# A change to a kernel

A Trainium2 kernel in raw Bass for eight cores. Each change is traced through the code before it is run; then its result is given, and at the end why.

## The inputs

From the reference program:

~~~python
D_MODEL = 1024
BATCH = 8
SEQ = 4096
DEPTH = 4
GRID_W = 64
CTX_LEN = 256
D_FF = 2752
N_MOD = 9
EPS = 1e-6
D_FOURIER = D_MODEL // 2
FOURIER_CH = 128
FOURIER_GROUPS = D_FOURIER // FOURIER_CH
D_SGU = D_MODEL // 2
SGU_CH = 128
SGU_GROUPS = D_SGU // SGU_CH
CHUNK = 128
HEAD_DIM = 128
N_HEADS = D_MODEL // HEAD_DIM
N_KV_HEADS = 2
GROUP = N_HEADS // N_KV_HEADS
ROPE_AXIS_DIM = HEAD_DIM // 2
ROPE_THETA = 10000.0
Q_BLOCK = 128
def setup_inputs(seed: int = 0) -> dict:
    key = jax.random.key(seed)
    ks = jax.random.split(key, 24)
    n_even = (DEPTH + 1) // 2
    n_odd = DEPTH // 2
    def nrm(k, shape, fan_in, s=1.0):
        return s * jax.random.normal(k, shape, jnp.float32) * (fan_in ** -0.5)
    def gain(k, shape):
        return 1.0 + 0.05 * jax.random.normal(k, shape, jnp.float32)
    return {
        "x": jax.random.normal(ks[0], (BATCH, SEQ, D_MODEL), jnp.float32),
        "c": jax.random.normal(ks[1], (BATCH, D_MODEL), jnp.float32),
        "ctx": jax.random.normal(ks[2], (BATCH, CTX_LEN, D_MODEL), jnp.float32),
        "c_ctx": jax.random.normal(ks[3], (D_MODEL,), jnp.float32),
        "w_mod": nrm(ks[4], (DEPTH, D_MODEL, N_MOD * D_MODEL), D_MODEL, 0.5),
        "b_mod": 0.02 * jax.random.normal(ks[5], (DEPTH, N_MOD * D_MODEL), jnp.float32),
        "g_ffn1": gain(ks[6], (DEPTH, D_MODEL)),
        "w_ffn1_gu": nrm(ks[7], (DEPTH, D_MODEL, 2 * D_FF), D_MODEL),
        "w_ffn1_down": nrm(ks[8], (DEPTH, D_FF, D_MODEL), D_FF),
        "g_mix": gain(ks[9], (DEPTH, D_MODEL)),
        "g_ffn2": gain(ks[10], (DEPTH, D_MODEL)),
        "w_ffn2_gu": nrm(ks[11], (DEPTH, D_MODEL, 2 * D_FF), D_MODEL),
        "w_ffn2_down": nrm(ks[12], (DEPTH, D_FF, D_MODEL), D_FF),
        "g_final": gain(ks[13], (D_MODEL,)),
        "w_in_ab": nrm(ks[14], (n_even, D_MODEL, D_FOURIER + 2 * D_SGU), D_MODEL),
        "g_v": gain(ks[15], (n_even, SGU_GROUPS, SGU_CH)),
        "w_s": nrm(ks[16], (n_even, SGU_GROUPS, CHUNK, CHUNK), CHUNK, 0.5),
        "b_s": 1.0 + 0.02 * jax.random.normal(ks[17], (n_even, SGU_GROUPS, CHUNK), jnp.float32),
        "w_out_ab": nrm(ks[18], (n_even, D_FOURIER + D_SGU, D_MODEL), D_FOURIER + D_SGU),
        "w_qkv": nrm(ks[19], (n_odd, D_MODEL, (N_HEADS + 2 * N_KV_HEADS) * HEAD_DIM), D_MODEL),
        "g_q": gain(ks[20], (n_odd, HEAD_DIM)),
        "g_k": gain(ks[21], (n_odd, HEAD_DIM)),
        "w_o": nrm(ks[22], (n_odd, N_HEADS * HEAD_DIM, D_MODEL), N_HEADS * HEAD_DIM),
    }
~~~

## The kernel

This version passes the check below. Parts that the changes do not touch are left out, as marked.

~~~python
import numpy as np
from contextlib import ExitStack
import ml_dtypes
import concourse.bass as bass
import concourse.mybir as mybir
from concourse.bass_utils import run_bass_kernel_spmd
F32 = mybir.dt.float32
BF16 = mybir.dt.bfloat16
AF = mybir.ActivationFunctionType
ALU = mybir.AluOpType
AX = mybir.AxisListType
D = 1024
DFF = 2752
NMOD = 9
EPS = 1e-6
KC = 8
FCH = 22
GRID_W = 64
TC = 256
HD = 128
NH = 8
NKV = 2
class Res:
    __slots__ = ("w", "r")
    def __init__(self):
        self.w = None
        self.r = {}
def mkres(n):
    return [Res() for _ in range(n)]
# ... lines 30 to 32 left out
        self.cnt = 0
class Prog:
    def __init__(self, nc, es):
        self.nc = nc
        self.es = es
        self.eng = {}
        for name, e in (("pe", nc.tensor), ("act", nc.scalar), ("dve", nc.vector),
                        ("pool", nc.gpsimd), ("sp", nc.sync)):
            sem = es.enter_context(nc.semaphore("s_" + name))
            self.eng[name] = dict(e=e, sem=sem, cnt=0, seen={})
# ... lines 43 to 49 left out
    def tile(self, name, shape, dt, off, n, split=False):
        size = (2 if dt == BF16 else 4) * int(np.prod(shape[1:]))
        self.uid += 1
        t = self.nc.alloc_sbuf_tensor_at("%s_a%d" % (name, self.uid), shape, dt, offset=self.base + off)
        lo = self.base + off
        self.where[id(t)] = (t, lo, lo + size)
        res = mkres(n)
        for i, r in enumerate(res):
            if split:
                self._own(r, lo + i * size // n, lo + (i + 1) * size // n)
            else:
                self._own(r, lo, lo + size)
        return t, res, size
# ... lines 63 to 72 left out
    def chan(self, kind="sp"):
        lst = self.ch_kind.setdefault(kind, [])
        idx = self.ch_kidx.get(kind, 0)
        if idx == len(lst):
            sem = self.es.enter_context(self.nc.semaphore("c%s%d" % (kind, idx)))
            c = Chan(sem)
            lst.append(c)
            self.pool_ch.append(c)
        self.ch_kidx[kind] = idx + 1
        return lst[idx]
    def _wait(self, en, ev):
        sem, val, owner = ev
        if owner == en and en == "pe":
            return
        E = self.eng[en]
        k = id(sem)
        if E["seen"].get(k, 0) >= val:
            return
        E["e"].wait_ge(sem, val)
        E["seen"][k] = val
    def _deps(self, en, reads, writes):
# ... lines 94 to 106 left out
        for ev in evs.values():
            self._wait(en, ev)
# ... lines 109 to 116 left out
    def op(self, en, fn, reads=(), writes=()):
        self._deps(en, reads, writes)
        E = self.eng[en]
        ins = fn(E["e"])
        E["cnt"] += 1
        ins.then_inc(E["sem"], 1)
        ev = (E["sem"], E["cnt"], en)
        self._commit(ev, reads, writes)
        return ev
    def dma(self, en, ch, out, in_, reads=(), writes=()):
        self._deps(en, reads, writes)
        E = self.eng[en]
        if ch.cnt:
            self._wait(en, (ch.sem, ch.cnt, None))
        ins = E["e"].dma_start(out=out, in_=in_)
        ch.cnt += 16
        ins.then_inc(ch.sem, 16)
        ev = (ch.sem, ch.cnt, None)
        self._commit(ev, reads, writes)
        return ev
    def barrier(self):
        sp = self.eng["sp"]
        for name, E in self.eng.items():
            if name != "sp" and E["cnt"] > 0:
                self._wait("sp", (E["sem"], E["cnt"], name))
        for c in self.pool_ch:
            if c.cnt:
                self._wait("sp", (c.sem, c.cnt, None))
        sp["cnt"] += 1
        sp["e"].sem_inc(sp["sem"], 1)
        ev = (sp["sem"], sp["cnt"], "sp")
        for name in self.eng:
            if name != "sp":
                self._wait(name, ev)
        for name, E in self.eng.items():
            for n2, E2 in self.eng.items():
                E["seen"][id(E2["sem"])] = E2["cnt"]
            for c in self.pool_ch:
                E["seen"][id(c.sem)] = c.cnt
        self.ch_kidx = {}
class G:
    pass
class Seq:
# ... lines 160 to 163 left out
        self.nt = nt
        self.ntiles = T // nt
        self.half = [mkres(2) for _ in range(self.ntiles)]
    def tile_ap(self, i, c0=0, c1=KC):
        return self.ap[c0 * 128:c1 * 128, i * self.nt:(i + 1) * self.nt].rearrange(
            "(k p) t -> p k t", p=128)
_UID = [0]
SKIP = set()
def sb(es, nc, name, shape, dt):
# ... lines 173 to 324 stand in the diff
        P.op("act", lambda e, c=c, s=s: e.activation(out=sq[s][:, :nt], in_=xt[:, c, :nt], func=AF.Square),
             reads=[R_x[c]], writes=[R_sq[s]])
        P.op("pe", lambda e, c=c, s=s: e.matmul(g.ps[bank][:, :nt], lhsT=g.ones_dm[:, :], rhs=sq[s][:, :nt],
                                                start=(c == 0), stop=(c == KC - 1)),
             reads=[R_sq[s]], writes=[g.Rps[bank]])
    P.op("act", lambda e: e.activation(out=sd[:, :nt], in_=g.ps[bank][:, :nt], func=AF.Ln, bias=g.eps_t[:, 0:1],
                                       scale=1.0), reads=[g.Rps[bank]], writes=[R_sd])
    P.op("act", lambda e: e.activation(out=rstd[:, :nt], in_=sd[:, :nt], func=AF.Exp, scale=-0.5),
         reads=[R_sd], writes=[R_rstd])
def emit_modnorm(P, g, l, n, s, xt, R_x, nt, hT, hoff, R_h, W):
    emit_norm_stats(P, g, xt, R_x, nt, W["sq"], W["R_sq"], W["bank"], W["rstd"], W["R_rstd"], W["sd"], W["R_sd"])
    for c in range(KC):
        ts = c % 2
# ... lines 338 to 347 stand in the diff
    W["R_sq"] = mkres(2)
    W["t"] = [sb(es, nc, "nt%d" % i, [128, 512], F32) for i in range(2)]
    W["R_t"] = mkres(2)
# ... lines 351 to 356 left out
def final_phase(P, g, seq, dst):
    nc = P.nc
    L = g.L
    with ExitStack() as es:
        xt = [sb(es, nc, "fxt%d" % i, [128, KC, 512], F32) for i in range(2)]
        R_x = [mkres(KC) for _ in range(2)]
# ... lines 363 to 372 left out
        ch_o = [P.chan(), P.chan()]
        nt = seq.nt
        oc = 0
        for i in range(seq.ntiles):
            sx = i % 2
            yf, R_yf = yfs[sx], R_yfs[sx]
            rstd, R_rstd, sd, R_sd = rstds[sx], R_rstds[sx], sds[sx], R_sds[sx]
            P.dma("sp", ch_x[sx], xt[sx][:, :, :nt], seq.tile_ap(i), reads=seq.half[i], writes=R_x[sx])
            emit_norm_stats(P, g, xt[sx], R_x[sx], nt, sq, R_sq, 0, rstd, R_rstd, sd, R_sd)
# ... lines 382 to 388 stand in the diff
                for h in range(2):
                    q = qq * 2 + h
                    for c in range(KC):
                        bank = 1 + h * 2 + c // 4
                        P.op("pe", lambda e, c=c, q=q, bank=bank: e.transpose(
                            out=g.ps[bank][:, (c % 4) * 128:(c % 4 + 1) * 128], in_=yf[:, c, q * 128:(q + 1) * 128],
                            identity=g.ident[:, :]), reads=[R_yf[c]], writes=[g.Rps[bank]])
# ... lines 396 to 408 left out
        P.barrier()
# ... lines 410 to 422 left out
    sq, R_sq, bank = W["sq"], W["R_sq"], W["bank"]
# ... lines 424 to 432 left out
        def f(c=c):
            sq_op(c)
            if c >= 1:
                st_op(c - 1)
# ... lines 437 to 439 left out
def norm_fin(P, g, nt, W):
    bank = W["bank"]
    P.op("act", lambda e: e.activation(out=W["sd"][:, :nt], in_=g.ps[bank][:, :nt], func=AF.Ln, bias=g.eps_t[:, 0:1],
                                       scale=1.0), reads=[g.Rps[bank]], writes=[W["R_sd"]])
    P.op("act", lambda e: e.activation(out=W["rstd"][:, :nt], in_=W["sd"][:, :nt], func=AF.Exp, scale=-0.5),
         reads=[W["R_sd"]], writes=[W["R_rstd"]])
def norm_apply_thunks(P, g, l, n, s, xt, R_x, nt, hT, hoff, R_h, W):
    def f(c):
        ts = c % 2
# ... lines 449 to 462 stand in the diff
        for i in range(ns):
            tl = [(seqx, 2 * i, 0), (seqx, 2 * i + 1, 1)]
            if i == ns - 1 and seqc is not None:
                tl.append((seqc, 0, 2))
            supers.append((jb, tl))
    NS = len(supers)
    o = [0]
    def at(name, shape, dt, n, split=False):
        t, r, sz = P.tile("f_" + name, shape, dt, o[0], n, split)
        o[0] += sz
        return t, r
    act, _ = at("act", [128, FCH, 1024], BF16, 1)
# ... lines 475 to 478 left out
    hT, _ = at("hT", [128, KC, 1024], BF16, 1)
    R_h = [mkres(KC) for _ in range(3)]
# ... lines 481 to 484 left out
    xt, R_x = [], []
# ... lines 486 to 504 left out
    rstd, R_rstd = at("rstd", [128, 512], F32, 1)
    R_rstd = R_rstd[0]
    actc, R_actc = at("actc", [128, FCH * 256], BF16, 1)
    R_actc = R_actc[0]
    hTc, _ = at("hTc", [128, KC, 256], BF16, 1)
    for r in R_h[2]:
        P.inherit(r, hTc)
    xc = actc[:, 0:4096].bitcast(F32).rearrange("p (k t) -> p k t", k=KC)
    actcv = actc[:, :].rearrange("p (f t) -> p f t", f=FCH)
    W = dict(sq=sq, R_sq=R_sq, t=sg, R_t=R_sg, rstd=rstd, R_rstd=R_rstd, sd=rstd, R_sd=R_rstd, bank=0)
    ch_x = [[P.chan(), P.chan()] for _ in range(3)]
    ch_st = [[P.chan(), P.chan()] for _ in range(3)]
# ... lines 517 to 523 stand in the diff
            return
        wts = jobs[supers[q // FCH][0]][2]
        l_ = jobs[supers[q // FCH][0]][0]
# ... lines 527 to 533 left out
        l_, n_, wts = jobs[jb][:3]
        P.dma("pool", ch_wd[q], wd[:, q, :, :], wts[2][l_, q, :, :].rearrange("p (f d) -> p f d", f=FCH),
              writes=[R_wd[q]])
    def load_half(tile, slot, hf):
        seq, ti, kind = tile
        c0 = hf * 4
        P.dma("sp", ch_x[slot][hf], xt[slot][:, c0:c0 + 4, :seq.nt], seq.tile_ap(ti, c0, c0 + 4),
              reads=[seq.half[ti][hf]], writes=R_x[slot][c0:c0 + 4])
    def store_half(tile, slot, hf):
        seq, ti, kind = tile
        c0 = hf * 4
        P.dma("sp", ch_st[slot][hf], seq.tile_ap(ti, c0, c0 + 4), xt[slot][:, c0:c0 + 4, :seq.nt],
                   reads=R_x[slot][c0:c0 + 4], writes=[seq.half[ti][hf]])
# ... lines 547 to 551 left out
        seq, ti, kind = tile
        l_, n_ = jobs[jb][:2]
        x_, Rx_ = src_of(tile, slot)
        nt = seq.nt
        hh, off = h_of(kind)
# ... lines 557 to 580 left out
        seq, ti, kind = tile
        nt = seq.nt
# ... lines 583 to 587 left out
        hh, off = h_of(kind)
# ... lines 589 to 603 left out
    def phase_b(tile, slot, jb, side, mid=None):
        seq, ti, kind = tile
        l_, n_ = jobs[jb][:2]
        nt = seq.nt
        side = sorted(side, key=lambda x: x[0])
        pos = 0
        si = 0
        for dch in range(KC):
            ob = 5 + st["o"] % 2
            st["o"] += 1
            for f in range(FCH):
# ... lines 615 to 623 left out
                while si < len(side) and side[si][0] <= pos:
                    side[si][1]()
                    si += 1
# ... lines 627 to 633 stand in the diff
                    mid(dch // 4)
        while si < len(side):
            side[si][1]()
# ... lines 637 to 646 stand in the diff
        for _, f in sorted(norm_side(supers[0][1][i], i, 0, 0, 2, 40, 1), key=lambda x: x[0]):
            f()
    pend_wd = [(0, q) for q in range(4)]
    cur = [0, 1, 2]
# ... lines 651 to 656 stand in the diff
        hasc = len(tl) == 3
        s0, s1, s2 = cur
        if hasc and si == 0:
# ... lines 660 to 690 stand in the diff
            side0 = norm_side(nx[1][0], s2, nx[0], 40 if hasc else 8, 10, 140 if hasc else 120, 4)
            if len(nx[1]) == 3:
                side1 = norm_side(nx[1][2], None, nx[0], 2, 4, 44, 3)
# ... lines 694 to 704 stand in the diff
    nc = P.nc
    j = l // 2
    T = seqx.T
    nh = T // 256
    ntx = seqx.ntiles
    with ExitStack() as es:
# ... lines 711 to 713 left out
        brow = sb(es, nc, "e_brow", [1, 512], F32)
# ... lines 715 to 723 left out
        chw = P.chan("pool")
        chs = P.chan()
# ... lines 726 to 772 left out
            def load(i):
                seq, ti, kind = tiles[i]
                P.dma("sp", ch_x[i % 2], xt[i % 2][:, :, :seq.nt], seq.tile_ap(ti), reads=seq.half[ti], writes=R_x[i % 2])
# ... lines 776 to 871 left out
        P.barrier()
        wout = sb(es, nc, "e_wout", [128, KC, D], BF16)
        R_w = Res()
        chw = P.chan("pool")
# ... lines 876 to 954 left out
            P.dma("sp", ch_x[i % 2], xt[i % 2][:, :, :seq.nt], seq.tile_ap(ti), reads=seq.half[ti], writes=R_x[i % 2])
# ... lines 956 to 975 left out
        P.barrier()
        es4.close()
        xt = [sb(es, nc, "e_xt%d" % i, [128, KC, 512], F32) for i in range(2)]
        R_x = [mkres(KC) for _ in range(2)]
# ... lines 980 to 983 left out
        for i, (seq, ti) in enumerate(ptiles):
# ... lines 985 to 988 left out
            for dch in range(KC):
                ob = 7 if dch % 2 == 0 else 0
                for k in range(KC):
                    src, R = (fT, R_f[seq.s][k]) if k < 4 else (sgu, R_sgu[rs])
                    P.op("pe", lambda e: e.matmul(
                        g.ps[ob][:, :nt], lhsT=wout[:, k, dch * 128:(dch + 1) * 128], rhs=src[:, k % 4, col:col + nt],
                        start=(k == 0), stop=(k == KC - 1)), reads=[R_w, R], writes=[g.Rps[ob]])
# ... lines 996 to 1002 stand in the diff
        P.barrier()
def odd_mixer(P, g, l, seqx, seqc, last):
    nc = P.nc
    j = l // 2
    T = seqx.T
# ... lines 1008 to 1010 left out
    with ExitStack() as es:
# ... lines 1012 to 1017 left out
        with ExitStack() as es2:
# ... lines 1019 to 1048 left out
                return hs
            def head_finish(gcol, hs, nt, rope, sx, dst_ap, Rdst):
                bank = 2 + hs
                P.op("act", lambda e: e.activation(out=hsq[hs][:, :nt], in_=g.ps[bank][:, :nt], func=AF.Square),
# ... lines 1053 to 1063 stand in the diff
                rbank = 6 + hs
                if rope:
                    P.op("pe", lambda e: e.matmul(g.ps[rbank][:, :nt], lhsT=g.rotm[:, :], rhs=t1b[hs][:, :nt],
                                                  start=True, stop=True), reads=[R_t1b[hs]], writes=[g.Rps[rbank]])
# ... lines 1068 to 1092 left out
                P.dma("sp", ch_x, xt[:, :, :nt], seq.tile_ap(ti), reads=seq.half[ti], writes=R_x)
# ... lines 1094 to 1114 left out
        P.barrier()
        with ExitStack() as es2:
# ... lines 1117 to 1144 left out
                P.dma("sp", ch_x[sx], xt[sx][:, :, :seq.nt], seq.tile_ap(ti), reads=seq.half[ti], writes=R_x[sx])
# ... lines 1146 to 1245 left out
            def proj_out(idx, dch):
                seq, ti = qtiles[idx]
                nt = seq.nt
                sx = idx % 2
# ... lines 1250 to 1256 stand in the diff
                        load_x(idx + 2)
            pend = []
            def proj_thunks(idx):
# ... lines 1260 to 1306 left out
        P.barrier()
def build_program(T, L=4, debug_stream=False):
    nc = bass.Bass("TRN2", target_bir_lowering=False)
    g = G()
    g.L = L
    n_even = (L + 1) // 2
    n_odd = max(L // 2, 1)
    def din(name, shape, dt=F32):
# ... lines 1315 to 1328 stand in the diff
                din("w_ffn2_down", [L, 4, 128, FCH * 256]))
    g.d_win = din("w_in_ab", [n_even, D, 1536])
    g.d_gv = din("g_v", [n_even, 4, 128])
    g.d_ws = din("w_s", [n_even, 4, 128, 128])
# ... lines 1333 to 1340 stand in the diff
    g.d_dftc = din("k_dftc", [3, 128, 128])
    nbe = (T // 4 + 1 + EVB - 1) // EVB
    g.d_dfte = din("k_dfte", [nbe, 2, 128, T // 256, EVB], BF16)
# ... lines 1344 to 1352 left out
    with ExitStack() as es:
        P = Prog(nc, es)
        g.psum = es.enter_context(nc.psum_tensor("ps", [128, 8, 512], F32))
# ... lines 1356 to 1387 stand in the diff
            if even:
                if "even" not in SKIP:
                    even_mixer(P, g, l, seqx, seqc)
            else:
                if "odd" not in SKIP:
                    odd_mixer(P, g, l, seqx, seqc, last)
# ... lines 1394 to 1400 stand in the diff
            P.dma("sp", chd, dbg_c[:, :], cT[:, :], reads=[r for h in seqc.half for r in h], writes=[g.R_out])
        final_phase(P, g, seqx, y)
    return nc
# ... lines 1404 to 1418 left out
    cc, sc_ = dft(128, 128 ** -0.5)
# ... lines 1420 to 1429 left out
    c2, s2 = dft(TC, TC ** -0.5)
    k["k_dftctx"] = np.stack([c2.astype(np.float32), s2.astype(np.float32)]).astype(bf)
    rows = T // GRID_W
# ... lines 1433 to 1438 left out
    k["k_rope"] = np.stack([np.cos(full).T, np.sin(full).T]).astype(np.float32)
    return k
_CACHE = {}
# ... lines 1442 to 1462 stand in the diff
        gu = f(inputs[nm + "_gu"])[:L].reshape(L, KC, 128, 2, DFF)
        nf = FCH - 1
        shared[nm + "_gu"] = np.ascontiguousarray(
# ... lines 1466 to 1472 left out
    n_even = (L + 1) // 2
    n_odd = max(L // 2, 1)
    for nm in ("w_in_ab", "g_v", "w_s", "b_s", "w_out_ab"):
# ... lines 1476 to 1483 stand in the diff
    c = f(inputs["c"])
    maps = []
    for b in range(B):
# ... lines 1487 to 1493 stand in the diff
    x = np.asarray(inputs["x"])
    B, T, _ = x.shape
    L = 4
# ... lines 1497 to 1504 left out
~~~

## The check

Each version is built for the chip and then run in the instruction-level simulator with its race detector on. The run must end, and the outputs must be finite and agree with the reference within bounds. A version can fail by a data race, a semaphore race, a deadlock, NaN or inf, wrong values, a read of memory that it has not written, or a refusal by the build. The simulator fills memory that was never written with NaN and refuses most reads of bytes that still belong to an earlier tile.

## Change 1, to the kernel above

~~~diff
--- before.py
+++ after.py
@@ -173,152 +173,119 @@
     _UID[0] += 1
     return es.enter_context(nc.sbuf_tensor("%s_%d" % (name, _UID[0]), shape, dt))
 def prologue(P, g):
-    nc = P.nc
     L = g.L
-    R_c = Res()
-    P.op("dve", lambda e: e.memset(g.ones_dm[:, :], 1.0 / D), writes=[R_c])
-    P.op("dve", lambda e: e.memset(g.ones_hd[:, :], 1.0 / HD), writes=[R_c])
-    P.op("dve", lambda e: e.memset(g.ones_1[:, :], 1.0), writes=[R_c])
-    P.op("dve", lambda e: e.memset(g.one11[:, :], 1.0), writes=[R_c])
-    P.op("dve", lambda e: e.memset(g.ones_b[:, :], 1.0), writes=[R_c])
-    P.op("dve", lambda e: e.memset(g.ones_q[:, :], 0.0), writes=[R_c])
-    P.op("dve", lambda e: e.memset(g.ones_q[:, 0:1], 1.0), writes=[R_c])
-    ch = P.chan()
-    P.dma("sp", ch, g.ident[:, :], g.d_ident[:, :], writes=[R_c])
-    P.dma("sp", ch, g.rotm_f[:, :], g.d_rot[:, :], writes=[R_c])
-    P.dma("sp", ch, g.dftc_f[:, :, :], g.d_dftc.rearrange("a p n -> p a n"), writes=[R_c])
-    P.op("dve", lambda e: e.tensor_copy(out=g.rotm[:, :], in_=g.rotm_f[:, :]), reads=[R_c], writes=[R_c])
-    P.op("dve", lambda e: e.tensor_copy(out=g.dftc[:, :, :], in_=g.dftc_f[:, :, :]), reads=[R_c], writes=[R_c])
-    with ExitStack() as es:
-        crow = sb(es, nc, "crow", [1, 2, D], F32)
-        grow = sb(es, nc, "grow", [1, 3 * L + 1, D], F32)
-        qkrow = sb(es, nc, "qkrow", [1, 4, HD], F32)
-        brow = sb(es, nc, "brow", [1, NMOD * D], F32)
-        R_brow = Res()
-        ch_b = P.chan()
-        sc = sb(es, nc, "sc", [128, KC, 2], F32)
-        NP = 9
-        PW = NMOD * D // NP
-        wm = [sb(es, nc, "wm%d" % i, [128, KC, PW], BF16) for i in range(2)]
-        scb = sb(es, nc, "scb", [128, KC, 2], BF16)
-        R_rows = Res()
-        ch2 = P.chan()
-        P.dma("sp", ch2, crow[0:1, 0, :], g.d_c[0:1, :], writes=[R_rows])
-        P.dma("sp", ch2, crow[0:1, 1, :], g.d_cctx[0:1, :], writes=[R_rows])
-        for n, dt_ in enumerate((g.d_gffn1, g.d_gmix, g.d_gffn2)):
-            P.dma("sp", ch2, grow[0:1, n * L:(n + 1) * L, :], dt_[0:1, :, :], writes=[R_rows])
-        P.dma("sp", ch2, grow[0:1, 3 * L, :], g.d_gfinal[0:1, :], writes=[R_rows])
-        n_odd = max(L // 2, 1)
-        P.op("dve", lambda e: e.memset(qkrow[0:1, :, :], 1.0), writes=[R_rows])
-        P.dma("sp", ch2, qkrow[0:1, 0:n_odd, :], g.d_gq[0:1, :, :], writes=[R_rows])
-        P.dma("sp", ch2, qkrow[0:1, 2:2 + n_odd, :], g.d_gk[0:1, :, :], writes=[R_rows])
-        ps = g.ps
-        Rp = g.Rps
-        for k in range(KC):
-            for s in range(2):
-                P.op("pe", lambda e, k=k, s=s: e.matmul(ps[0][:, 2 * k + s:2 * k + s + 1],
-                                                       lhsT=crow[0:1, s, k * 128:(k + 1) * 128],
-                                                       rhs=g.one11[0:1, 0:1], start=True, stop=True),
-                     reads=[R_rows, R_c], writes=[Rp[0]])
-        R_sc = Res()
-        P.op("act", lambda e: e.activation(out=sc[:, :, :].rearrange("p k s -> p (k s)"), in_=ps[0][:, 0:16],
-                                           func=AF.Silu), reads=[Rp[0]], writes=[R_sc])
-        P.op("dve", lambda e: e.tensor_copy(out=scb[:, :, :], in_=sc[:, :, :]), reads=[R_sc], writes=[R_sc])
-        ng = 3 * L + 1
-        for n in range(ng):
-            for k in range(KC):
-                P.op("pe", lambda e, n=n, k=k: e.matmul(ps[1][:, n * KC + k:n * KC + k + 1],
-                                                       lhsT=grow[0:1, n, k * 128:(k + 1) * 128],
-                                                       rhs=g.one11[0:1, 0:1], start=True, stop=True),
-                     reads=[R_rows, R_c], writes=[Rp[1]])
-        for n in range(4):
-            P.op("pe", lambda e, n=n: e.matmul(ps[1][:, ng * KC + n:ng * KC + n + 1],
-                                               lhsT=qkrow[0:1, n, :], rhs=g.one11[0:1, 0:1],
-                                               start=True, stop=True),
-                 reads=[R_rows, R_c], writes=[Rp[1]])
-        P.op("dve", lambda e: e.tensor_copy(out=g.gT[:, :, :].rearrange("p n k -> p (n k)"),
-                                            in_=ps[1][:, 0:ng * KC]), reads=[Rp[1]], writes=[g.R_mods])
-        P.op("dve", lambda e: e.tensor_copy(out=g.gqk[:, 0:4], in_=ps[1][:, ng * KC:ng * KC + 4]),
-             reads=[Rp[1]], writes=[g.R_mods])
-        P.op("dve", lambda e: e.tensor_scalar(out=g.gqk[:, 4:6], in0=g.gqk[:, 0:2], scalar1=float(HD) ** -0.5,
-                                              scalar2=None, op0=ALU.mult), reads=[g.R_mods], writes=[g.R_mods])
-        R_wm = mkres(2)
-        chw = [P.chan("pool"), P.chan("pool")]
-        pi = 0
-        for l in range(L):
-            P.dma("sp", ch_b, brow[0:1, :], g.d_bmod[0:1, l, :], writes=[R_brow])
-            for pc in range(NP):
-                slot = pi % 2
-                P.dma("pool", chw[slot], wm[slot][:, :, :],
-                      g.d_wmod[l, :, pc * PW:(pc + 1) * PW].rearrange("(k p) n -> p k n", p=128),
-                      writes=[R_wm[slot]])
-                bank = 2 + slot
-                for cc in range(PW // 128):
-                    gc = pc * (PW // 128) + cc
-                    for k in range(KC):
-                        P.op("pe", lambda e, k=k, cc=cc, slot=slot, bank=bank: e.matmul(
-                            ps[bank][:, 2 * cc:2 * cc + 2], lhsT=wm[slot][:, k, cc * 128:(cc + 1) * 128],
-                            rhs=scb[:, k, :], start=(k == 0), stop=False),
-                            reads=[R_wm[slot], R_sc], writes=[Rp[bank]])
-                    P.op("pe", lambda e, cc=cc, gc=gc, l=l, bank=bank: e.matmul(
-                        ps[bank][:, 2 * cc:2 * cc + 2], lhsT=brow[0:1, gc * 128:(gc + 1) * 128],
-                        rhs=g.one11[0:1, 0:2], start=False, stop=True),
-                        reads=[R_brow, R_c], writes=[Rp[bank]])
-                nch = PW // 128
-                P.op("dve", lambda e, l=l, pc=pc, bank=bank, nch=nch: e.tensor_copy(
-                    out=g.mods[:, l, pc * nch:(pc + 1) * nch, :].rearrange("p c s -> p (c s)"),
-                    in_=ps[bank][:, 0:2 * nch]), reads=[Rp[bank]], writes=[g.R_mods])
-                pi += 1
-        for l in range(L):
-            for n in range(3):
-                sh_i, sc_i, gt_i = 3 * n, 3 * n + 1, 3 * n + 2
-                P.op("dve", lambda e, l=l, n=n, sc_i=sc_i: e.tensor_scalar(
-                    out=g.GS[:, l, n, :, :], in0=g.mods[:, l, sc_i * KC:(sc_i + 1) * KC, :], scalar1=1.0,
-                    scalar2=None, op0=ALU.add), reads=[g.R_mods], writes=[g.R_mods])
-                P.op("dve", lambda e, l=l, n=n: e.tensor_tensor(
-                    out=g.GS[:, l, n, :, :], in0=g.GS[:, l, n, :, :],
-                    in1=g.gT[:, n * L + l, :].unsqueeze(2).broadcast_to([128, KC, 2]), op=ALU.mult),
-                    reads=[g.R_mods], writes=[g.R_mods])
-                P.op("dve", lambda e, l=l, n=n, gt_i=gt_i: e.tensor_scalar(
-                    out=g.GT[:, l, n, :, :], in0=g.mods[:, l, gt_i * KC:(gt_i + 1) * KC, :],
-                    scalar1=(1.0 if n == 1 else 0.5), scalar2=None, op0=ALU.mult),
-                    reads=[g.R_mods], writes=[g.R_mods])
-        P.barrier()
+    Rc = Res()
+    nr = L * 9 * KC
+    nb = (nr + 127) // 128
+    n_odd = max(L // 2, 1)
+    ng = 3 * L + 1
+    o = [0]
+    def at(name, shape, dt, n=1, split=False):
+        t, r, sz = P.tile("p_" + name, shape, dt, o[0], n, split)
+        o[0] += sz
+        return t, r
+    rows, R_rows = at("rows", [128, 128], F32, 9)
+    brow, R_brow = at("brow", [128, nb, 128], F32, nb, True)
+    rotf, R_rot = at("rotf", [128, 128], F32)
+    dftf, R_df = at("dftf", [128, 3, 128], F32)
+    wm0, R_wm0 = at("wm0", [128, 3, KC, KC * 128], BF16, 3, True)
+    R_id = Res()
+    P.op("dve", lambda e: e.memset(rows[:, :], 0.0), writes=R_rows)
+    P.op("dve", lambda e: e.memset(brow[:, nb - 1, :], 0.0), writes=[R_brow[nb - 1]])
+    P.dma("sp", P.chan(), g.ident[:, :], g.d_ident[:, :], writes=[R_id])
+    for i in range(3):
+        P.dma("pool", P.chan("pool"), wm0[:, i, :, :], g.d_wmod[0, i * KC:(i + 1) * KC, :, :].rearrange("c p n -> p c n"),
+              writes=[R_wm0[i]])
+    r0 = 0
+    ri = 0
+    for src, cnt in ((g.d_c, KC), (g.d_cctx, KC), (g.d_gffn1, L * KC), (g.d_gmix, L * KC), (g.d_gffn2, L * KC),
+                     (g.d_gfinal, KC), (g.d_gq, n_odd), (g.d_gk, n_odd)):
+        if ri == 6:
+            rq = r0
+        if ri == 7:
+            r0 = rq + 2
+        P.dma("sp", P.chan(), rows[r0:r0 + cnt, :], src[:, :], reads=[], writes=[R_rows[ri]])
+        r0 += cnt
+        ri += 1
+    for b in range(nb):
+        w = min(128, nr - b * 128)
+        P.dma("sp", P.chan(), brow[0:w, b, :], g.d_bmod[b * 128:b * 128 + w, :], writes=[R_brow[b]])
+    P.dma("sp", P.chan(), rotf[:, :], g.d_rot[:, :], writes=R_rot)
+    P.dma("sp", P.chan(), dftf[:, :, :], g.d_dftc.rearrange("a p n -> p a n"), writes=R_df)
+    for t, v in ((g.ones_dm, 1.0 / D), (g.ones_hd, 1.0 / HD), (g.ones_b, 1.0), (g.ones_q, 0.0)):
+        P.op("dve", lambda e: e.memset(t[:, :], v), writes=[Rc])
+    P.op("dve", lambda e: e.memset(g.ones_q[:, 0:1], 1.0), writes=[Rc])
+    P.op("pe", lambda e: e.transpose(out=g.ps[5][:, 0:128], in_=rows[:, :], identity=g.ident[:, :]),
+         reads=R_rows + [R_id], writes=[g.Rps[5]])
+    P.op("act", lambda e: e.activation(out=g.scb[:, :, :], in_=g.ps[5][:, 0:16].rearrange("p (s k) -> p s k", s=2),
+                                       func=AF.Silu), reads=[g.Rps[5]], writes=[g.R_scb])
+    P.op("dve", lambda e: e.tensor_copy(out=g.gT[:, :, :].rearrange("p n k -> p (n k)"),
+                                        in_=g.ps[5][:, 16:16 + ng * KC]), reads=[g.Rps[5]], writes=[g.R_gT])
+    P.op("dve", lambda e: e.tensor_copy(out=g.gqk[:, 0:4], in_=g.ps[5][:, rq:rq + 4]), reads=[g.Rps[5]], writes=[g.R_gT])
+    P.op("dve", lambda e: e.tensor_scalar(out=g.gqk[:, 4:6], in0=g.gqk[:, 0:2], scalar1=float(HD) ** -0.5,
+                                          scalar2=None, op0=ALU.mult), reads=[g.R_gT], writes=[g.R_gT])
+    for b in range(nb):
+        P.op("pe", lambda e: e.transpose(out=g.ps[6][:, b * 128:(b + 1) * 128], in_=brow[:, b, :],
+                                         identity=g.ident[:, :]), reads=[R_brow[b], R_id], writes=[g.Rps[6]])
+    P.op("dve", lambda e: e.tensor_copy(out=g.bT[:, 0:nr], in_=g.ps[6][:, 0:nr]), reads=[g.Rps[6]], writes=[g.R_gT])
+    for ch in range(3 * KC):
+        mods_chunk(P, g, 0, ch, wm0[:, ch // KC, ch % KC, :], R_wm0[ch // KC])
+    P.op("dve", lambda e: e.tensor_copy(out=g.rotm[:, :], in_=rotf[:, :]), reads=R_rot, writes=[Rc])
+    P.op("dve", lambda e: e.tensor_copy(out=g.dftc[:, :, :], in_=dftf[:, :, :]), reads=R_df, writes=[Rc])
+    for en in ("pe", "act"):
+        P._wait(en, Rc.w)
+def mods_chunk(P, g, l, ch, wm, R_wm):
+    i = ch // KC
+    hb = i % 2
+    c0 = hb * 16 + (ch % KC) * 2
+    for k in range(KC):
+        P.op("pe", lambda e: e.matmul(g.ps[7][:, c0:c0 + 2], lhsT=wm[:, k * 128:(k + 1) * 128], rhs=g.scb[:, :, k],
+                                      start=(k == 0), stop=(k == KC - 1)), reads=[R_wm, g.R_scb], writes=[g.R_m7[hb]])
+    if ch % KC == KC - 1:
+        n = i // 3
+        Rm = g.R_m[l][n]
+        md = g.mods[:, l, i * KC:(i + 1) * KC, :]
+        P.op("dve", lambda e: e.tensor_tensor(
+            out=md, in0=g.ps[7][:, hb * 16:hb * 16 + 16].rearrange("p (c s) -> p c s", s=2),
+            in1=g.bT[:, l * 72 + i * KC:l * 72 + (i + 1) * KC].unsqueeze(2).broadcast_to([128, KC, 2]), op=ALU.add),
+            reads=[g.R_m7[hb], g.R_gT], writes=[Rm])
+        if i % 3 == 1:
+            P.op("dve", lambda e: e.scalar_tensor_tensor(
+                out=g.GS[:, l, n, :, :], in0=md, scalar=1.0,
+                in1=g.gT[:, n * g.L + l, :].unsqueeze(2).broadcast_to([128, KC, 2]), op0=ALU.add, op1=ALU.mult),
+                reads=[Rm, g.R_gT], writes=[Rm])
+        if i % 3 == 2:
+            P.op("dve", lambda e: e.tensor_scalar(
+                out=g.GT[:, l, n, :, :], in0=md, scalar1=(1.0 if n == 1 else 0.5), scalar2=None, op0=ALU.mult),
+                reads=[Rm], writes=[Rm])
+def mods_steps(P, g, items, off):
+    bufs, R, chs = [], [], []
+    for i in range(2):
+        t, r, sz = P.tile("m_wm%d" % i, [128, KC * 128], BF16, off + i * 2048, 1)
+        bufs.append(t)
+        R.append(r[0])
+        chs.append(P.chan("pool"))
+    def load(i):
+        if i < len(items):
+            l, ch = items[i]
+            P.dma("pool", chs[i % 2], bufs[i % 2][:, :], g.d_wmod[l, ch, :, :], writes=[R[i % 2]])
+    out = []
+    for i in range(len(items)):
+        def f(i=i):
+            if i == 0:
+                load(0)
+                load(1)
+                return
+            mods_chunk(P, g, items[i - 1][0], items[i - 1][1], bufs[(i - 1) % 2], R[(i - 1) % 2])
+            load(i + 1)
+        out.append(f)
+    if items:
+        out.append(lambda: mods_chunk(P, g, items[-1][0], items[-1][1], bufs[(len(items) - 1) % 2],
+                                      R[(len(items) - 1) % 2]))
+    return out
 def shift_ap(g, l, n, c, s):
     i = 3 * n
     return g.mods[:, l, i * KC + c, s:s + 1]
-def to_feature_major(P, g, src, seq):
-    nc = P.nc
-    with ExitStack() as es:
-        xin = [sb(es, nc, "xin%d" % i, [128, D], F32) for i in range(3)]
-        xo = [sb(es, nc, "xo%d" % i, [128, KC, 512], F32) for i in range(2)]
-        R_in = mkres(3)
-        R_o = mkres(2)
-        ch_in = [P.chan() for _ in range(3)]
-        ch_o = [P.chan() for _ in range(2)]
-        nq = seq.nt // 128
-        cnt = 0
-        for i in range(seq.ntiles):
-            so = i % 2
-            for q in range(nq):
-                si = cnt % 3
-                cnt += 1
-                r0 = i * seq.nt + q * 128
-                P.dma("sp", ch_in[si], xin[si][:, :], src[r0:r0 + 128, :], writes=[R_in[si]])
-                for c in range(KC):
-                    P.op("pe", lambda e, c=c, q=q, si=si: e.transpose(
-                        out=g.ps[c][:, q * 128:(q + 1) * 128], in_=xin[si][:, c * 128:(c + 1) * 128],
-                        identity=g.ident[:, :]), reads=[R_in[si]], writes=[g.Rps[c]])
-            for c in range(KC):
-                en = "dve" if c % 2 == 0 else "act"
-                if en == "dve":
-                    P.op("dve", lambda e, c=c, so=so: e.tensor_copy(out=xo[so][:, c, :seq.nt], in_=g.ps[c][:, :seq.nt]),
-                         reads=[g.Rps[c]], writes=[R_o[so]])
-                else:
-                    P.op("act", lambda e, c=c, so=so: e.copy(out=xo[so][:, c, :seq.nt], in_=g.ps[c][:, :seq.nt]),
-                         reads=[g.Rps[c]], writes=[R_o[so]])
-            P.dma("sp", ch_o[so], seq.tile_ap(i), xo[so][:, :, :seq.nt], reads=[R_o[so]], writes=seq.half[i])
-        P.barrier()
 def emit_norm_stats(P, g, xt, R_x, nt, sq, R_sq, bank, rstd, R_rstd, sd, R_sd):
     for c in range(KC):
         s = c % 2
@@ -338,10 +305,10 @@
         tb = W["t"][ts]
         P.op("dve", lambda e, c=c, tb=tb: e.scalar_tensor_tensor(
             out=tb[:, :nt], in0=xt[:, c, :nt], scalar=g.GS[:, l, n, c, s:s + 1], in1=W["rstd"][:, :nt],
-            op0=ALU.mult, op1=ALU.mult), reads=[R_x[c], W["R_rstd"], g.R_mods], writes=[W["R_t"][ts]])
+            op0=ALU.mult, op1=ALU.mult), reads=[R_x[c], W["R_rstd"], g.R_m[l][n]], writes=[W["R_t"][ts]])
         P.op("act", lambda e, c=c, tb=tb: e.activation(
             out=hT[:, c, hoff:hoff + nt], in_=tb[:, :nt], func=AF.Identity, bias=shift_ap(g, l, n, c, s),
-            scale=1.0), reads=[W["R_t"][ts], g.R_mods], writes=[R_h[c]])
+            scale=1.0), reads=[W["R_t"][ts], g.R_m[l][n]], writes=[R_h[c]])
 def alloc_norm_work(es, nc, bank, inplace=False):
     W = {}
     W["sq"] = [sb(es, nc, "nsq%d" % i, [128, 512], BF16) for i in range(2)]
@@ -382,7 +349,7 @@
             for c in range(KC):
                 P.op("dve", lambda e, c=c, sx=sx: e.scalar_tensor_tensor(
                     out=yf[:, c, :nt], in0=xt[sx][:, c, :nt], scalar=g.gT[:, 3 * L, c:c + 1], in1=rstd[:, :nt],
-                    op0=ALU.mult, op1=ALU.mult), reads=[R_x[sx][c], R_rstd, g.R_mods], writes=[R_yf[c]])
+                    op0=ALU.mult, op1=ALU.mult), reads=[R_x[sx][c], R_rstd, g.R_gT], writes=[R_yf[c]])
             for qq in range(nt // 256):
                 so = oc % 2
                 oc += 1
@@ -449,14 +416,14 @@
         tb = W["t"][ts]
         P.op("dve", lambda e: e.scalar_tensor_tensor(
             out=tb[:, :nt], in0=xt[:, c, :nt], scalar=g.GS[:, l, n, c, s:s + 1], in1=W["rstd"][:, :nt],
-            op0=ALU.mult, op1=ALU.mult), reads=[R_x[c], W["R_rstd"], g.R_mods], writes=[W["R_t"][ts]])
+            op0=ALU.mult, op1=ALU.mult), reads=[R_x[c], W["R_rstd"], g.R_m[l][n]], writes=[W["R_t"][ts]])
         P.op("act", lambda e: e.activation(
             out=hT[:, c, hoff:hoff + nt], in_=tb[:, :nt], func=AF.Identity, bias=shift_ap(g, l, n, c, s),
-            scale=1.0), reads=[W["R_t"][ts], g.R_mods], writes=[R_h[c]])
+            scale=1.0), reads=[W["R_t"][ts], g.R_m[l][n]], writes=[R_h[c]])
     return [lambda c=c: f(c) for c in range(KC)]
-FR = 5
-def ffn_phase(P, g, jobs):
+def ffn_phase(P, g, jobs, todo=(), raw=None):
     nc = P.nc
+    FR = 4 if raw else 5
     supers = []
     for jb, (l_, n_, wts, seqx, seqc) in enumerate(jobs):
         ns = seqx.ntiles // 2
@@ -517,7 +484,48 @@
     ch_c = P.chan()
     ch_w = [P.chan("pool") for _ in range(FR)]
     ch_wd = [P.chan("pool") for _ in range(4)]
-    st = dict(p=0, o=0)
+    st = dict(p=0, o=0, x=0)
+    if raw:
+        xin, R_xin = [], []
+        for i in range(2):
+            t, r = at("xin%d" % i, [128, 512], F32, 1)
+            xin.append(t)
+            R_xin.append(r[0])
+        ch_in = [P.chan(), P.chan()]
+    bg = mods_steps(P, g, todo, o[0]) if todo else []
+    nbg = (len(bg) + (NS - 1) * FCH - 1) // max((NS - 1) * FCH, 1)
+    def raw_half(tile, dst, Rd, hf, bank):
+        seq, ti, kind = tile
+        src = raw[1] if kind == 2 else raw[0]
+        c0 = hf * 4
+        dmas, moves = [], []
+        for tb in range(seq.nt // 128):
+            s = st["x"] % 2
+            st["x"] += 1
+            def fd(tb=tb, s=s):
+                r0 = ti * seq.nt + tb * 128
+                P.dma("sp", ch_in[s], xin[s][:, :], src[r0:r0 + 128, c0 * 128:c0 * 128 + 512], writes=[R_xin[s]])
+            def fm(tb=tb, s=s):
+                for c in range(4):
+                    P.op("pe", lambda e: e.transpose(out=g.ps[bank][:, c * 128:(c + 1) * 128],
+                                                     in_=xin[s][:, c * 128:(c + 1) * 128], identity=g.ident[:, :]),
+                         reads=[R_xin[s]], writes=[g.Rps[bank]])
+                P.op("dve", lambda e: e.tensor_copy(
+                    out=dst[:, c0:c0 + 4, tb * 128:(tb + 1) * 128],
+                    in_=g.ps[bank][:, :].rearrange("p (c t) -> p c t", c=4)), reads=[g.Rps[bank]], writes=Rd[c0:c0 + 4])
+            dmas.append(fd)
+            moves.append(fm)
+        return dmas, moves
+    def raw_seq(tile, dst, Rd, hfs, bank):
+        dm, mv = [], []
+        for hf in hfs:
+            a, b = raw_half(tile, dst, Rd, hf, bank)
+            dm += a
+            mv += b
+        out = []
+        for i in range(len(dm) + 1):
+            out.append(lambda i=i: ((dm[i]() if i < len(dm) else None), (mv[i - 1]() if i else None)))
+        return out
     P.op("dve", lambda e: e.memset(act[64:128, FCH - 1, :], 0.0), writes=[R_act[FCH - 1][0], R_act[FCH - 1][1]])
     def load_w(q):
         if q >= NS * FCH:
@@ -627,7 +635,7 @@
             P.op("dve", lambda e: e.scalar_tensor_tensor(
                 out=xt[slot][:, dch, :nt], in0=g.ps[ob][:, :nt], scalar=g.GT[:, l_, n_, dch, seq.s:seq.s + 1],
                 in1=xt[slot][:, dch, :nt], op0=ALU.mult, op1=ALU.add),
-                reads=[g.Rps[ob], R_x[slot][dch], g.R_mods], writes=[R_x[slot][dch]])
+                reads=[g.Rps[ob], R_x[slot][dch], g.R_m[l_][n_]], writes=[R_x[slot][dch]])
             if dch % 4 == 3:
                 store_half(tile, slot, dch // 4)
                 if mid is not None:
@@ -637,10 +645,13 @@
             si += 1
     for q in range(3):
         load_w(q)
-    for hf in range(2):
-        load_half(supers[0][1][0], 0, hf)
-    for hf in range(2):
-        load_half(supers[0][1][1], 1, hf)
+    for i in range(2):
+        if raw:
+            for f in raw_seq(supers[0][1][i], xt[i], R_x[i], (0, 1), 5 + i):
+                f()
+        else:
+            for hf in range(2):
+                load_half(supers[0][1][i], i, hf)
     for q in range(3, FR - 1):
         load_w(q)
     for i in range(2):
@@ -651,6 +662,10 @@
     q = 0
     def load_ctx_norm(tl):
         seq = tl[2][0]
+        if raw:
+            for f in raw_seq(tl[2], xc, [R_actc] * KC, (0, 1), 7):
+                f()
+            return
         P.dma("sp", ch_c, xc, seq.tile_ap(0), reads=seq.half[0], writes=[R_actc])
     for si, (jb, tl) in enumerate(supers):
         nx = supers[si + 1] if si + 1 < NS else None
@@ -660,31 +675,45 @@
             load_ctx_norm(tl)
             for _, f in sorted(norm_side(tl[2], None, jb, 0, 2, 40, 1), key=lambda x: x[0]):
                 f()
+        xq = []
         for f in range(FCH):
             load_w(q + FR - 1)
             if pend_wd and f >= 2 and f % 3 == 2:
                 load_wd(*pend_wd.pop(0))
-            if f == 4:
+            if raw and f == 4:
+                if hasc:
+                    xq = raw_seq(tl[2], xt[s2], R_x[s2], (0, 1), 6)
+                elif nx:
+                    xq = raw_seq(nx[1][0], xt[s2], R_x[s2], (0, 1), 6)
+            if raw and xq and f >= 4:
+                xq.pop(0)()
+            if f == 4 and not raw:
                 if hasc:
                     for hf in range(2):
                         load_half(tl[2], s2, hf)
                 elif nx:
                     for hf in range(2):
                         load_half(nx[1][0], s2, hf)
-            for tile in tl:
+            for ti_, tile in enumerate(tl):
                 phase_a(q, tile)
+                if ti_ == 0:
+                    for _ in range(nbg):
+                        if bg:
+                            bg.pop(0)()
             q += 1
         while pend_wd:
             load_wd(*pend_wd.pop(0))
+        while xq:
+            xq.pop(0)()
         if nx and len(nx[1]) == 3:
             load_ctx_norm(nx[1])
         if hasc:
             def mid_c(hf):
-                if nx:
+                if nx and not raw:
                     load_half(nx[1][0], s2, hf)
             phase_b(tl[2], s2, jb, [], mid_c)
         def mid_0(hf):
-            if nx:
+            if nx and not raw:
                 load_half(nx[1][1], s0, hf)
         side0, side1 = [], []
         if nx:
@@ -694,11 +723,19 @@
                 side1 += norm_side(nx[1][1], s0, nx[0], 72, 7, 136, 4)
             else:
                 side1 = norm_side(nx[1][1], s0, nx[0], 20, 12, 132, 4)
+        if nx and raw:
+            x0 = raw_seq(nx[1][1], xt[s0], R_x[s0], (0, 1), 1)
+            side0 += [(96 + 16 * i, f) for i, f in enumerate(x0[:5])]
+            side1 = [(4 + 14 * i, f) for i, f in enumerate(x0[5:])] + [(p + 8, f) for p, f in side1]
         phase_b(tl[0], s0, jb, side0, mid_0)
         phase_b(tl[1], s1, jb, side1)
         cur = [s2, s0, s1]
         if nx and nx[0] != jb:
             pend_wd = [(nx[0], qq) for qq in range(4)]
+    while bg:
+        bg.pop(0)()
+    g.Rps[7].r.update(g.R_m7[0].r)
+    g.Rps[7].r.update(g.R_m7[1].r)
     P.barrier()
 EVB = 342
 def even_mixer(P, g, l, seqx, seqc):
@@ -996,7 +1033,7 @@
                 P.op("dve", lambda e: e.scalar_tensor_tensor(
                     out=xt[sx][:, dch, :nt], in0=g.ps[ob][:, :nt], scalar=g.GT[:, l, 1, dch, seq.s:seq.s + 1],
                     in1=xt[sx][:, dch, :nt], op0=ALU.mult, op1=ALU.add),
-                    reads=[g.Rps[ob], R_x[sx][dch], g.R_mods], writes=[R_x[sx][dch]])
+                    reads=[g.Rps[ob], R_x[sx][dch], g.R_m[l][1]], writes=[R_x[sx][dch]])
             P.dma("sp", ch_st[sx], seq.tile_ap(ti), xt[sx][:, :, :nt], reads=R_x[sx], writes=seq.half[ti])
             if i + 2 < len(ptiles):
                 load_x(i + 2)
@@ -1053,11 +1090,11 @@
                      reads=[g.Rps[bank]], writes=[R_hsq[hs]])
                 P.op("act", lambda e: e.activation(out=t1f[hs][:, :nt], in_=g.ps[bank][:, :nt], func=AF.Identity,
                                                    scale=g.gqk[:, gcol:gcol + 1]),
-                     reads=[g.Rps[bank], g.R_mods], writes=[R_t1f[hs]])
+                     reads=[g.Rps[bank], g.R_gT], writes=[R_t1f[hs]])
                 if rope:
                     P.op("act", lambda e: e.activation(out=t1b[hs][:, :nt], in_=g.ps[bank][:, :nt], func=AF.Identity,
                                                        scale=g.gqk[:, gcol:gcol + 1]),
-                         reads=[g.Rps[bank], g.R_mods], writes=[R_t1b[hs]])
+                         reads=[g.Rps[bank], g.R_gT], writes=[R_t1b[hs]])
                 sbank = 4 + hs
                 P.op("pe", lambda e: e.matmul(g.ps[sbank][:, :nt], lhsT=g.ones_hd[:, :], rhs=hsq[hs][:, :nt],
                                               start=True, stop=True), reads=[R_hsq[hs]], writes=[g.Rps[sbank]])
@@ -1250,7 +1287,7 @@
                 P.op("dve", lambda e: e.scalar_tensor_tensor(
                     out=xt[sx][:, dch, :nt], in0=g.ps[PROJ][:, :nt], scalar=g.GT[:, l, 1, dch, seq.s:seq.s + 1],
                     in1=xt[sx][:, dch, :nt], op0=ALU.mult, op1=ALU.add),
-                    reads=[g.Rps[PROJ], R_x[sx][dch], g.R_mods], writes=[R_x[sx][dch]])
+                    reads=[g.Rps[PROJ], R_x[sx][dch], g.R_m[l][1]], writes=[R_x[sx][dch]])
                 if dch == KC - 1:
                     P.dma("sp", ch_st[sx], seq.tile_ap(ti), xt[sx][:, :, :nt], reads=R_x[sx], writes=seq.half[ti])
                     if idx + 2 < len(qtiles):
@@ -1315,14 +1352,14 @@
         return nc.dram_tensor(name, shape, dt, kind="ExternalInput").ap()
     g.d_x = din("x", [T, D])
     g.d_ctx = din("ctx", [TC, D])
-    g.d_c = din("c", [1, D])
-    g.d_cctx = din("c_ctx", [1, D])
-    g.d_wmod = din("w_mod", [L, D, NMOD * D])
-    g.d_bmod = din("b_mod", [1, L, NMOD * D])
-    g.d_gffn1 = din("g_ffn1", [1, L, D])
-    g.d_gmix = din("g_mix", [1, L, D])
-    g.d_gffn2 = din("g_ffn2", [1, L, D])
-    g.d_gfinal = din("g_final", [1, D])
+    g.d_c = din("c", [KC, 128])
+    g.d_cctx = din("c_ctx", [KC, 128])
+    g.d_wmod = din("w_mod", [L, 9 * KC, 128, KC * 128])
+    g.d_bmod = din("b_mod", [L * 9 * KC, 128])
+    g.d_gffn1 = din("g_ffn1", [L * KC, 128])
+    g.d_gmix = din("g_mix", [L * KC, 128])
+    g.d_gffn2 = din("g_ffn2", [L * KC, 128])
+    g.d_gfinal = din("g_final", [KC, 128])
     g.w_ffn1 = (din("w_ffn1_gu", [L, FCH - 1, 128, 2048]), din("w_ffn1_gl", [L, 128, 1024]),
                 din("w_ffn1_down", [L, 4, 128, FCH * 256]))
     g.w_ffn2 = (din("w_ffn2_gu", [L, FCH - 1, 128, 2048]), din("w_ffn2_gl", [L, 128, 1024]),
@@ -1333,8 +1370,8 @@
     g.d_bs = din("b_s", [n_even, 4, 128])
     g.d_wout = din("w_out_ab", [n_even, D, D])
     g.d_wqkv = din("w_qkv", [n_odd, D, 1536])
-    g.d_gq = din("g_q", [1, n_odd, HD])
-    g.d_gk = din("g_k", [1, n_odd, HD])
+    g.d_gq = din("g_q", [n_odd, HD])
+    g.d_gk = din("g_k", [n_odd, HD])
     g.d_wo = din("w_o", [n_odd, D, D])
     g.d_ident = din("k_ident", [128, 128])
     g.d_rot = din("k_rot", [128, 128])
@@ -1356,32 +1393,33 @@
         g.ps = [g.psum[:, i, :] for i in range(8)]
         g.Rps = mkres(8)
         g.R_out = Res()
-        g.R_mods = Res()
+        g.R_gT = Res()
+        g.R_scb = Res()
+        g.R_m7 = mkres(2)
+        g.R_m = [mkres(3) for _ in range(L)]
         g.ones_dm = sb(es, nc, "ones_dm", [128, 128], BF16)
         g.ones_hd = sb(es, nc, "ones_hd", [128, 128], BF16)
-        g.ones_1 = sb(es, nc, "ones_1", [128, 128], BF16)
-        g.one11 = sb(es, nc, "one11", [1, 2], F32)
         g.ones_b = sb(es, nc, "ones_b", [128, 128], BF16)
         g.ones_q = sb(es, nc, "ones_q", [128, 32], BF16)
         g.eps_t = sb(es, nc, "eps_t", [128, 1], F32)
         g.ident = sb(es, nc, "ident", [128, 128], F32)
-        g.rotm_f = sb(es, nc, "rotm_f", [128, 128], F32)
         g.rotm = sb(es, nc, "rotm", [128, 128], BF16)
-        g.dftc_f = sb(es, nc, "dftc_f", [128, 3, 128], F32)
         g.dftc = sb(es, nc, "dftc", [128, 3, 128], BF16)
         g.mods = sb(es, nc, "mods", [128, L, NMOD * KC, 2], F32)
         g.gT = sb(es, nc, "gT", [128, 3 * L + 1, KC], F32)
+        g.scb = sb(es, nc, "scb", [128, 2, KC], BF16)
+        g.bT = sb(es, nc, "bT", [128, L * 72], F32)
         g.gqk = sb(es, nc, "gqk", [128, 8], F32)
         g.GS = sb(es, nc, "GS", [128, L, 3, KC, 2], F32)
         g.GT = sb(es, nc, "GT", [128, L, 3, KC, 2], F32)
-        P.op("dve", lambda e: e.memset(g.eps_t[:, :], EPS), writes=[g.R_mods])
+        P.op("dve", lambda e: e.memset(g.eps_t[:, :], EPS), writes=[g.R_gT])
         P.base = int(nc.sbuf_base)
         seqx = Seq(xT, T, 0, 512)
         seqc = Seq(cT, TC, 1, 256)
         prologue(P, g)
-        to_feature_major(P, g, g.d_x, seqx)
-        to_feature_major(P, g, g.d_ctx, seqc)
-        ffn_phase(P, g, [(0, 0, g.w_ffn1, seqx, seqc)])
+        todo = [[(0, ch) for ch in range(3 * KC, 9 * KC)],
+                [(ll, ch) for ll in range(1, L) for ch in range(9 * KC)]]
+        ffn_phase(P, g, [(0, 0, g.w_ffn1, seqx, seqc)], todo[0], (g.d_x, g.d_ctx))
         for l in range(L):
             last = l == L - 1
             even = l % 2 == 0
@@ -1394,7 +1432,7 @@
             jobs = [(l, 2, g.w_ffn2, seqx, None if last else seqc)]
             if not last:
                 jobs.append((l + 1, 0, g.w_ffn1, seqx, seqc))
-            ffn_phase(P, g, jobs)
+            ffn_phase(P, g, jobs, todo[1] if l == 0 else [])
         if debug_stream:
             chd = P.chan()
             P.dma("sp", chd, dbg_x[:, :], xT[:, :], reads=[r for h in seqx.half for r in h], writes=[g.R_out])
@@ -1442,21 +1480,23 @@
 def make_in_maps(inputs, T, L, B):
     f = lambda a: np.ascontiguousarray(np.asarray(a, dtype=np.float32))
     shared = {
-        "c_ctx": f(inputs["c_ctx"]).reshape(1, D),
-        "w_mod": f(inputs["w_mod"])[:L],
-        "b_mod": f(inputs["b_mod"])[:L].reshape(1, L, NMOD * D),
-        "g_ffn1": f(inputs["g_ffn1"])[:L].reshape(1, L, D),
-        "g_mix": f(inputs["g_mix"])[:L].reshape(1, L, D),
-        "g_ffn2": f(inputs["g_ffn2"])[:L].reshape(1, L, D),
-        "g_final": f(inputs["g_final"]).reshape(1, D),
+        "c_ctx": f(inputs["c_ctx"]).reshape(KC, 128),
+        "w_mod": np.ascontiguousarray(
+            f(inputs["w_mod"])[:L].reshape(L, KC, 128, 9 * KC, 128).transpose(0, 3, 2, 1, 4)).reshape(
+                L, 9 * KC, 128, KC * 128),
+        "b_mod": f(inputs["b_mod"])[:L].reshape(L * 9 * KC, 128),
+        "g_ffn1": f(inputs["g_ffn1"])[:L].reshape(L * KC, 128),
+        "g_mix": f(inputs["g_mix"])[:L].reshape(L * KC, 128),
+        "g_ffn2": f(inputs["g_ffn2"])[:L].reshape(L * KC, 128),
+        "g_final": f(inputs["g_final"]).reshape(KC, 128),
         "w_in_ab": f(inputs["w_in_ab"]),
         "g_v": f(inputs["g_v"]),
         "w_s": f(inputs["w_s"]),
         "b_s": f(inputs["b_s"]),
         "w_out_ab": f(inputs["w_out_ab"]),
         "w_qkv": f(inputs["w_qkv"]),
-        "g_q": f(inputs["g_q"]).reshape(1, -1, HD),
-        "g_k": f(inputs["g_k"]).reshape(1, -1, HD),
+        "g_q": f(inputs["g_q"]).reshape(-1, HD),
+        "g_k": f(inputs["g_k"]).reshape(-1, HD),
         "w_o": f(inputs["w_o"]),
     }
     for nm in ("w_ffn1", "w_ffn2"):
@@ -1476,8 +1516,8 @@
         shared[nm] = shared[nm][:n_even]
     for nm in ("w_qkv", "w_o"):
         shared[nm] = shared[nm][:n_odd]
-    shared["g_q"] = shared["g_q"][:, :n_odd]
-    shared["g_k"] = shared["g_k"][:, :n_odd]
+    shared["g_q"] = shared["g_q"][:n_odd]
+    shared["g_k"] = shared["g_k"][:n_odd]
     shared.update(host_constants(T))
     x = f(inputs["x"])
     ctx = f(inputs["ctx"])
@@ -1487,7 +1527,7 @@
         m = dict(shared)
         m["x"] = x[b]
         m["ctx"] = ctx[b]
-        m["c"] = c[b].reshape(1, D)
+        m["c"] = c[b].reshape(KC, 128)
         maps.append(m)
     return maps
 def kernel(**inputs):
~~~

### Trace

1. Hunks in order.
- prologue: rewritten on `P.tile` at offset 0 (rows, brow, rotf, dftf, wm0); transposes into banks 5 and 6; closing `P.barrier()` removed.
- `mods_chunk`: accumulates into bank 7, columns `hb*16..hb*16+16`, under `g.R_m7[hb]`; DVE reads that half into mods, GS, GT.
- `mods_steps`: two 2048-byte weight buffers, pool channels.
- `to_feature_major` removed with its barriers.
- `g.R_mods` split into `R_gT`, `R_m[l][n]`.
- `ffn_phase`: FR 4 when raw; xin tiles; `raw_seq` transposes through banks 5, 6, 7, 1; `bg` steps after `phase_a` of tile 0.
- Tail merges `R_m7` readers into `Rps[7]`.
- DRAM shapes and host layouts changed; `scb`, `bT` added.

2. Row packing. c 0..7, cctx 8..15, gffn1 16..47, gmix 48..79, gffn2 80..111, gfinal 112..119, rq=120, gq 120..121, gk 122..123. `gT` copies columns 16..16+13*8=120. `gqk[:,0:4]` copies 120..123. nr=288, nb=3, last block w=32 over a memset block; bank 6 columns 0..383 are written, 0..287 read. The indices are consistent and every byte read is written.

3. Host `w_mod`: transpose(0,3,2,1,4) gives [l, ch, p, k*128+n], which matches `wm[:, k*128:(k+1)*128]` as lhsT. `rhs=g.scb[:, :, k]` gives two columns, s=0,1. The fp32-to-bf16 loads go on "pool", the queue that casts. No fault.

4. Bank 5 in the prologue. PE transpose writes it as pe count 1. Then:
- `P.op("act", ... in_=g.ps[5][:, 0:16] ... reads=[g.Rps[5]], writes=[g.R_scb])`
- `P.op("dve", ... in_=g.ps[5][:, 16:16 + ng * KC]), reads=[g.Rps[5]], writes=[g.R_gT])`
Does anything order these two? Both list `Rps[5]` as a read only. ACT waits for pe≥1. DVE waits for pe≥1 and for its own eps memset on `R_gT`. No shared written resource exists between them. The old code put the ACT read on bank 0 and the DVE reads on bank 1, so this pairing is new. The Trainium skill, page "PSUM — Partial Sum Buffer", states that two engines on one bank and quadrant collide, a ScalarE read against a VectorE read included, also at disjoint columns. The body of `_deps` (lines 94 to 106) is left out, so a read-against-read rule there cannot be seen. From the printed lines this is an unordered pair, released by the same increment.

5. Bank 7 in the prologue loop, ch 0..23.
- ch 0..7: i=0, hb=0, columns 0..15, `writes=[g.R_m7[0]]`. After ch=7 DVE reads `g.ps[7][:, 0:16]` with `reads=[g.R_m7[0], g.R_gT]`.
- ch 8: i=1, hb=1, c0=16, `reads=[R_wm, g.R_scb], writes=[g.R_m7[1]]`, with R_wm=`R_wm0[1]`.
Is the ch=8 matmul held until the DVE read of half 0 completes? `R_m7[1]` is a fresh Res with no writer and no reader. `R_wm0[1]` is a DMA event and `R_scb` an ACT event. `g.Rps[7]` is not named. No wait on the DVE semaphore arises for that read, whatever `_deps` does with these lists. The DVE read starts once the ch=7 matmuls complete, and the 64 matmuls of ch 8..15 run at that time, on all 128 partitions of the same bank. The same skill page gives the rule to guard PSUM by bank and quadrant, not by address. This is a PE write against a DVE read in one bank, unordered on every schedule.
- ch 16: hb=0 again, waits on the reader of half 0, but not on the DVE read of half 1 issued after ch=15. The conflict repeats.

6. Accumulation bits in bank 7. Each chunk has `start=(k == 0)` and finishes its eight matmuls before the next chunk begins; matmuls complete in program order. A later start clears bits, not data, so finished columns stay readable. Values are right apart from step 5.

7. First `ffn_phase`, bank 7 under a second name. With T=4096, ntiles=8, ns=4, so the context tile joins si=3. `load_ctx_norm` runs at the end of si=2 with bank 7 under `g.Rps[7]`, overwriting columns 0..511. The todo has 48 items, 49 steps, nbg=ceil(49/66)=1, one step per f: 22 in si=0, 22 in si=1, 5 in si=2. All mods steps are issued by f=4 of si=2. The transposes come 17 f later and do not name `R_m7`; order against the last DVE read can only be indirect, through waits such as those of `phase_a`, whose lines are left out. The merge into `Rps[7].r` comes only at the tail. This is met far later than step 5.

8. Removed barrier. The FFN tiles reuse offset 0 over rows, brow, wm0. `_own` (lines 63 to 72) decides whether new Res objects inherit pending accesses; it is left out. `Rc.w` is the last DVE copy, and `P._wait(en, Rc.w)` holds pe and act, so later ACT use of `eps_t` and PE use of `ones_dm` follow it. `ident` is waited through `R_id` by the first transpose, which covers later PE transposes.

9. Channels. Without a barrier `ch_kidx` keeps counting: 14 sp and 3 pool in the prologue, then about 15 sp and 10 pool in the FFN. Each DMA has its own channel, and `dma` waits `ch.cnt` before reuse. About 50 semaphores is under the 256 on the core, of which some are reserved; no semaphore race shows.

10. Slot s0 refill. `x0` has 8 DMAs, 9 steps. Step 1 moves half 0 (chunks 0..3) at position 112; dch 3 completes at position 88, so the DVE update and `store_half` are already issued and `writes=Rd[0:4]` waits on the store. Steps at 128, 144 finish half 0 with step 160; half 1 moves are in `side1`, after dch 7. The norm start for s0 shifts to 28 with stride 12, against moves at 4, 18, 32, 46; `norm_side` is left out, so whether chunks 4..7 are read before position 46 is not decided here.

11. Slot s2 when hasc: si=3 is the last super of the raw phase, nx is None, so the skipped `mid_c` load is not needed.

12. Later phase: 216 items, 217 steps, NS=8, nbg=ceil(217/154)=2, 44 per super. Layer 1, n=0 needs items to 23, done in si=0; job 1 starts its norm at the end of si=3. `R_m[1][0]` is written in time. The SBUF total cannot be formed, lines 475 to 504 being left out; one ring slot is dropped in the raw phase against 8192 added bytes.

13. Ranking. No build refusal shows in the printed lines. The first unordered pair in program order is step 4, ACT and DVE reading bank 5. The certain one is step 5: DVE reading one half of bank 7 while PE writes the other, under separate `R_m7` resources, on every schedule. Both are bank conflicts in the prologue, ahead of steps 7, 8 and 10. A pass needs the detector to compare bytes only, since the columns are disjoint. The forecast is a data race.

Verdict before the run: it fails with a data race (chance of passing: 36 in 100).

### Result

The version failed with a data race.

~~~text
PsumBankConflict: PSUM bank conflict (core 0): DVE READ(ps) and the earlier Activation READ(ps) both use PSUM bank 5, partitions 0-31, and nothing orders them: the earlier instruction is Activation instruction #1 and engine DVE is only synchronized with Activation instructions through #0.
Prior Instruction I-91 : ACT Activation out=[dt.bfloat16@scb_11_set:[[16, 128], [1, 16]]] in=[dt.float32@ps_set+2560:[[4096, 128], [1, 16]], 0, 1, 0] func=ActivationFunctionType.Silu  update:S[s_act]++1
Current Instruction I-93 : DVE TensorCopy out=[dt.float32@gT_10_set:[[104, 128], [1, 104]]] in=[dt.float32@ps_set+2576:[[4096, 128], [1, 104]]]  update:S[s_dve]++1
~~~

## Why change 1 failed

Another version passed the same check. Against the failing version (the hunks that bear on the fault; 2 others are left out):

~~~diff
--- before.py
+++ after.py
@@ -218,7 +218,7 @@
     P.op("pe", lambda e: e.transpose(out=g.ps[5][:, 0:128], in_=rows[:, :], identity=g.ident[:, :]),
          reads=R_rows + [R_id], writes=[g.Rps[5]])
     P.op("act", lambda e: e.activation(out=g.scb[:, :, :], in_=g.ps[5][:, 0:16].rearrange("p (s k) -> p s k", s=2),
-                                       func=AF.Silu), reads=[g.Rps[5]], writes=[g.R_scb])
+                                       func=AF.Silu), reads=[], writes=[g.R_scb, g.Rps[5]])
     P.op("dve", lambda e: e.tensor_copy(out=g.gT[:, :, :].rearrange("p n k -> p (n k)"),
                                         in_=g.ps[5][:, 16:16 + ng * KC]), reads=[g.Rps[5]], writes=[g.R_gT])
     P.op("dve", lambda e: e.tensor_copy(out=g.gqk[:, 0:4], in_=g.ps[5][:, rq:rq + 4]), reads=[g.Rps[5]], writes=[g.R_gT])
@@ -240,7 +240,7 @@
     c0 = hb * 16 + (ch % KC) * 2
     for k in range(KC):
         P.op("pe", lambda e: e.matmul(g.ps[7][:, c0:c0 + 2], lhsT=wm[:, k * 128:(k + 1) * 128], rhs=g.scb[:, :, k],
-                                      start=(k == 0), stop=(k == KC - 1)), reads=[R_wm, g.R_scb], writes=[g.R_m7[hb]])
+                                      start=(k == 0), stop=(k == KC - 1)), reads=[R_wm, g.R_scb], writes=[g.Rps[7]])
     if ch % KC == KC - 1:
         n = i // 3
         Rm = g.R_m[l][n]
@@ -248,7 +248,7 @@
         P.op("dve", lambda e: e.tensor_tensor(
             out=md, in0=g.ps[7][:, hb * 16:hb * 16 + 16].rearrange("p (c s) -> p c s", s=2),
             in1=g.bT[:, l * 72 + i * KC:l * 72 + (i + 1) * KC].unsqueeze(2).broadcast_to([128, KC, 2]), op=ALU.add),
-            reads=[g.R_m7[hb], g.R_gT], writes=[Rm])
+            reads=[g.Rps[7], g.R_gT], writes=[Rm])
         if i % 3 == 1:
             P.op("dve", lambda e: e.scalar_tensor_tensor(
                 out=g.GS[:, l, n, :, :], in0=md, scalar=1.0,
~~~

The `rows` transpose writes bank 5, and two engines then read it. The Silu (I-91) reads `g.ps[5][:, 0:16]`, at 2560 = 5 × 512. The `gT` copy (I-93) reads 13 × 8 = 104 columns from 2576 = 2560 + 16. Both carry only `reads=[g.Rps[5]]`; their writes, `g.R_scb` and `g.R_gT`, differ. Each waits for the transpose, neither for the other. The message confirms it: DVE is synchronized with Activation only through #0.

The rule stands in the Trainium skill, page "PSUM — Partial Sum Buffer": two engines on one bank and quadrant collide, a ScalarE read against a VectorE read included, also at disjoint columns. The message agrees. In the kernel before the change the Silu read bank 0 and the copies read bank 1, which kept them apart.

The repair declares the Silu as `reads=[], writes=[g.R_scb, g.Rps[5]]`. The Silu still follows the transpose, and the DVE copies now wait for its increment of `s_act`. That is a real order and a cure. Putting bank 7 under `g.Rps[7]` instead of `g.R_m7[hb]` removes a second conflict of this kind, which the run did not reach.

A chip is exposed too: both reads are released by one PE increment, and by that page an overlap raises the collision error and gives readers wrong data (not run).

The trace in hindsight. Step 4 decided it: it named the ACT and DVE reads of bank 5 and the bank rule, and step 13 placed the pair first. Its doubt over the left-out `_deps` is settled: no wait arises between two readers. Step 5's bank 7 fault was not reached; the passing version does not have it, since both halves go under `g.Rps[7]`, which also removes step 7's second name. Step 9's counts hold: ident 1, rows 8, brow 3, rotf 1, dftf 1 give 14 sp in the prologue, and `ch_w` 4, `ch_wd` 4, `mods_steps` 2 give 10 pool in the FFN. Steps 7, 8, 10 and 12 rested on left-out lines.

To carry over. When a change gathers several results into one PSUM bank, check every pair of different engines that touch that bank, reader against reader and disjoint columns included, for a semaphore wait. A tracker that orders only writes against reads, or that splits one bank into two resources, can leave such pairs unordered.
